# Transformer layer with four token mixers and a gated feed-forward network

A Trainium2 kernel in Tile, and a series of changes to it. Each change is traced through the code, then its result is given.

The kernel feeds normalized tokens to four mixers (`sgu`, `pool`, the windowed attention `swa` and the attention `stick`), projects their joined output in `out_proj`, and runs a feed-forward network in two blocks of `TB = 1024` tokens. Most large products are made on the tensor engine from high and low F32R parts, and the scalar, vector and GpSimd engines do the rest. The mixers and `out_proj` are Python generators: `merge` and `mixed` fix the order in which code is written by advancing one generator at the yields of another. PSUM is shared through the tags "mm", "z" and "tr" with two slots each and "ms" and "acc" with one, while SBUF tiles of `feeda` and `feed` share tags such as "v", "u", "ga" and "gb". Data dependences are ordered by generated semaphores, and a tile takes its slot at its first write, in code order within its tag.

## The inputs

The reference program's inputs, by name, type and shape:

~~~text
x: float32 [1, 2048, 1024]
w_in: float32 [1, 1024, 2048]
w_out: float32 [1, 1024, 1024]
sgu_w: float32 [1, 4, 128, 128]
sgu_b: float32 [1, 4, 128]
pool_w: float32 [1, 4, 64, 64]
pool_scale: float32 [1, 256]
swa_sinks: float32 [1, 4]
rel_bias: float32 [32, 4]
mix_out_gain: float32 [1, 1024]
norm_mix: float32 [1, 1024]
norm_ffn: float32 [1, 1024]
w_gate_up: float32 [1, 1024, 5632]
w_down: float32 [1, 2816, 1024]
norm_final: float32 [1024]
~~~

## The kernel

This version passes the check below. Parts that the changes do not touch are left out, as marked.

~~~python
import math
from contextlib import ExitStack
import numpy as np
import concourse.bass as bass
import concourse.tile as tile
from concourse import mybir
F32 = mybir.dt.float32
F32R = mybir.dt.float32r
AF = mybir.ActivationFunctionType
ALU = mybir.AluOpType
PSUM = bass.MemoryType.PSUM
P = 128
T = 2048
D = 1024
KT = D // P
DFF = 2816
NF = DFF // P
HD = 64
CH = 512
NCH = T // CH
NB = T // P
SUB = 256
NS = T // SUB
EPS = 1e-6
NEG = -1e30
TCKW = dict(schedule_with_timeline_sim=True)
GELU_C = 2.0 * math.sqrt(2.0 / math.pi)
A_U, A_V, B_IN, C_Q, C_K, C_V, D_Q, D_K, D_V = 0, 256, 512, 768, 1024, 1152, 1280, 1536, 1792
def _t5_bucket(dist):
    df = np.maximum(dist, 1).astype(np.float32)
    large = 16 + (np.log(df / np.float32(16)) / np.float32(math.log(8.0)) * np.float32(16)).astype(np.int32)
    return np.where(dist < 16, dist, np.minimum(large, 31))
def _constants():
# ... lines 34 to 43 left out
    c["onehot"] = oh
    c["outside"] = np.where(inside, 0.0, NEG).astype(np.float32)[None, :]
    win = np.array([2, 4, 8, 16])
    inv = np.zeros((P, 2), np.float32)
    head = np.zeros((P, 2, 16), np.float32)
    for g in range(4):
        rows = slice((g % 2) * HD, (g % 2) * HD + HD)
        inv[rows, g // 2] = 1.0 / win[g]
        head[rows, g // 2] = 1.0 / np.minimum(np.arange(16) + 1, win[g])
# ... lines 53 to 55 left out
def _layout(inputs):
# ... lines 57 to 62 left out
    def cols(*ranges):
        return np.concatenate([w[:, :, lo:lo + n] for lo, n in ranges], 2)
# ... lines 65 to 74 left out
    a["norm_ffn"] = f["norm_ffn"]
    a["norm_final"] = f["norm_final"][None, :]
    a["sgu_wT"] = f["sgu_w"][0].transpose(2, 0, 1)
    a["sgu_bT"] = f["sgu_b"][0].T
# ... lines 79 to 85 left out
TB = 1024
NT = TB // P
KS = NCH + 1
ON_G = []
LEAD = 4
R7 = 3.0
MIX = 0.35
def build(nc, tc, A):
    with ExitStack() as top:
        _build(nc, tc, A, top)
def _build(nc, tc, A, top):
    V, S, G = nc.vector, nc.scalar, nc.gpsimd
    def load(out, in_):
        nc.sync.dma_start(out, in_)
    const = top.enter_context(tc.tile_pool(name="const", bufs=1))
    dram = top.enter_context(tc.tile_pool(name="dram", bufs=1, space=bass.MemoryType.DRAM))
    yd = [dram.tile([SUB, D], F32, name=f"yd{s}") for s in range(NS)]
    vd = [dram.tile([CH, 256], F32, name=f"vd{c}") for c in range(NCH)]
    x2d = [dram.tile([CH, D], F32, name=f"x2d{c}") for c in range(NCH)]
    hn = [dram.tile([P, D], F32, name=f"hn{i}") for i in range(NB)]
    biasd = dram.tile([4, P, 384], F32, name="biasd")
    cd = [dram.tile([3, P, SUB], F32, name=f"cd{s}") for s in range(NS)]
    rbcd = [dram.tile([P, SUB], F32, name=f"rbcd{s}") for s in range(NS)]
    gmix = const.tile([P, KT], F32, name="gmix")
    load(gmix, A["norm_mix"])
    mhalf = const.tile([P, 16], F32, name="mhalf")
    G.memset(mhalf, -0.5)
    ident = const.tile([P, P], F32, name="ident")
    ones = const.tile([P, P], F32, name="ones")
    def rstd(out, ss, n, pool):
        k = ss.shape[-1]
        t = pool.tile([P, k], F32, name="rs_t", tag=f"rs{k}", bufs=2)
        V.tensor_scalar(t, ss, 1.0 / n, EPS, op0=ALU.mult, op1=ALU.add)
        G.tensor_tensor(out, t, mhalf[:, :k], op=ALU.pow)
    def normed(pool, x, g, out):
        ss = pool.tile([P, 1], F32, name="fss", tag="fss", bufs=2)
        S.activation(out, x, AF.Square, accum_out=ss)
        r = pool.tile([P, 1], F32, name="fr", tag="fr", bufs=2)
        rstd(r, ss, D, pool)
        V.scalar_tensor_tensor(out, x, r, g, op0=ALU.mult, op1=ALU.mult)
    psum = top.enter_context(tc.tile_pool(name="psum", bufs=2, space=PSUM))
    rx = const.tile([P, NB], F32, name="rx")
    with ExitStack() as ph1:
        c1 = ph1.enter_context(tc.tile_pool(name="c1", bufs=1, side="left"))
        sb = ph1.enter_context(tc.tile_pool(name="sb", bufs=2, side="left"))
        stack = c1.tile([P, HD], F32, name="stack")
        tfix = [c1.tile([P, CH + 1], F32, name=f"tfix{i}") for i in range(2)]
# ... lines 133 to 135 left out
        kstack = [c1.tile([P, KS, CH], F32R, name=f"kstack{h}") for h in range(2)]
        vstack = c1.tile([P, NB, 2, P], F32R, name="vstack")
        spare = []
        def raw_tile(shape, name):
            if spare and name == "wraw":
                tag, n = spare.pop(0)
                return sb.tile(shape, F32, name=name, tag=tag, bufs=n)
            return pp.tile(shape, F32, name=name, tag="raw", bufs=3)
        def stats(s):
            ss = pp.tile([P, 2], F32, name="ss")
# ... lines 146 to 152 left out
            bc = psum.tile([P, CH], F32, name="bc", tag="ms", bufs=1)
            for i in range(2):
                dg = pp.tile([P, P], F32, name="dg", tag="k1")
                V.tensor_scalar(dg, ident, rx[:, 2 * s + i:2 * s + i + 1], None, op0=ALU.mult)
                nc.tensor.matmul(bc[:, i * P:(i + 1) * P], ones, dg, start=True, stop=True)
            rbc = pp.tile([P, SUB], F32, name="rbc", tag="rbc", bufs=2)
# ... lines 159 to 161 left out
        def stored_stats(s):
            rbc = pp.tile([P, SUB], F32, name="rbc", tag="rbc", bufs=2)
            load(rbc, rbcd[s])
            return rbc
        def make_h(s, half, on_v=False):
            tok = slice(s * SUB, (s + 1) * SUB)
            xr = raw_tile([P, 4, SUB], "xr")
            load(xr, A["xT"][half * CH:(half + 1) * CH, tok].rearrange("(k p) t -> p k t", p=P))
            out = []
            for k in (0, 2):
                h = pp.tile([P, 2, 2, SUB], F32R, name="h", tag="h", bufs=6)
                S.copy(h[:, :, 0], xr[:, k:k + 2])
                (V if on_v else G).tensor_tensor(h[:, :, 1], xr[:, k:k + 2], h[:, :, 0].bitcast(F32),
                                                 op=ALU.subtract)
                out.append(h)
            return out
        def split_w(src, name, tag="w", bufs=5, eng=G, k0=0, step=KT):
            _, kt, n = src.shape
            w = (fa if tag == "wv" else pp).tile([P, 2, kt, n], F32R, name=name, tag=tag, bufs=bufs)
            per = min(kt, D // n, step)
            for k in range(0, kt, per):
                raw = raw_tile([P, per, n], "wraw")
                load(raw, src[:, k:k + per])
                g = gmix[:, k0 + k:k0 + k + per].rearrange("p (k o) -> p k o", o=1).broadcast_to([P, per, n])
                V.tensor_tensor(raw, raw, g, op=ALU.mult)
                S.copy(w[:, 0, k:k + per], raw)
                eng.tensor_tensor(w[:, 1, k:k + per], raw, w[:, 0, k:k + per].bitcast(F32), op=ALU.subtract)
            return w
        banks = ["mm", "mm", "z", "z", "tr", "tr"]
        def bank_of():
            return psum.tile([P, CH], F32, name="ps", tag=banks.pop(0) if banks else "mm")
        def proj_cm(h, w):
            ps = bank_of()
            o = ps[:, :SUB]
            for k in range(KT):
                hk = h[k // 2][:, k % 2]
                nc.tensor.matmul(o, w[:, 0, k], hk[:, 0], start=k == 0, stop=False)
                nc.tensor.matmul(o, w[:, 0, k], hk[:, 1], start=False, stop=False)
                nc.tensor.matmul(o, w[:, 1, k], hk[:, 0], start=False, stop=k == KT - 1)
            return o
        def proj_tm(h, w, n, i):
            ps = bank_of()
            o = ps[:, :n]
            t = slice(i * P, (i + 1) * P)
            for k in range(KT):
                hk = h[k // 2][:, k % 2, :, t]
                nc.tensor.matmul(o, hk[:, 0], w(k, 0), start=k == 0, stop=False)
                nc.tensor.matmul(o, hk[:, 0], w(k, 1), start=False, stop=False)
                nc.tensor.matmul(o, hk[:, 1], w(k, 0), start=False, stop=k == KT - 1)
            return o
        def scaled(ps, rbc):
            t = pp.tile([P, SUB], F32, name="sc", tag="k1")
            V.tensor_tensor(t, ps, rbc, op=ALU.mult)
            return t
        def dup_q(t, outs, cols):
            for h in range(2):
                q = outs[h]
                r = slice(h * HD, h * HD + HD)
                o = slice((1 - h) * HD, (1 - h) * HD + HD)
                S.copy(q[r, 0, cols], t[r])
                V.tensor_tensor(q[r, 1, cols], t[r], q[r, 0, cols].bitcast(F32), op=ALU.subtract)
                S.copy(q[o, :, cols], q[r, :, cols].bitcast(F32))
        def stack_k(t, outs):
            for h in range(2):
                r = slice(h * HD, h * HD + HD)
                o = slice((1 - h) * HD, (1 - h) * HD + HD)
                S.copy(outs[h][r], t[r])
                V.tensor_tensor(outs[h][o], t[r], outs[h][r].bitcast(F32), op=ALU.subtract)
        def put_v(b, src, scale=1.0):
            src = src.rearrange("p (h d) -> p h d", h=2)
            S.activation(vstack[:, b, :, 0:HD], src, AF.Copy, scale=scale)
            V.scalar_tensor_tensor(vstack[:, b, :, HD:P], src, scale, vstack[:, b, :, 0:HD].bitcast(F32),
                                   op0=ALU.mult, op1=ALU.subtract)
        def stick(c, pair, q):
            ysb = sb.tile([P, 4, 2, HD], F32, name="ysb", tag="ysb", bufs=1)
            acc = [None, None]
            carry = [[1.0] * 4 for _ in range(2)]
            def weights(h, j, i, out):
                n = P * (i + 1) if j == c else CH
                c0 = CH - n
                z = psum.tile([P, CH], F32, name="z", tag="z")
# ... lines 243 to 249 left out
                w = sb.tile([P, CH], F32, name="s", tag="s", bufs=6)
# ... lines 251 to 255 left out
                pr = sb.tile([P, CH + 1], F32, name="pr", tag="pr", bufs=2)
                V.tensor_tensor_scan(pr[:, c0:][:, ::-1], t[:, c0:][:, ::-1], t[:, c0:][:, ::-1],
                                     carry[h][i], op0=ALU.mult, op1=ALU.bypass)
                if j > 0:
                    carry[h][i] = sb.tile([P, 1], F32, name="cr", tag="cr", bufs=12)
# ... lines 261 to 263 left out
            def turn(h, j, kb, wq):
                lo = kb if j == c else 0
                r = slice(lo * P, CH)
                tr = psum.tile([P, CH], F32, name="tr", tag="tr")
                for i in range(lo, 4):
                    col = (3 - i + kb) * P if j == c else kb * P
                    nc.tensor.transpose(tr[:, i * P:(i + 1) * P], wq[i][:, col:col + P], ident)
                wt = sb.tile([P, 2, CH], F32R, name="wt", tag="wt", bufs=2)
                S.copy(wt[:, 0, r], tr[:, r])
                V.tensor_tensor(wt[:, 1, r], tr[:, r], wt[:, 0, r].bitcast(F32), op=ALU.subtract)
                return h, j, kb, r, wt
            def values(h, j, kb, r, wt):
                vs = vstack[:, 4 * j + kb, h, :]
                first = j == c and kb == 0
                if first:
                    acc[h] = psum.tile([P, CH], F32, name="acc", tag="acc", bufs=1)
                nc.tensor.matmul(acc[h][:, r], vs, wt[:, 0, r], start=first, stop=False)
                nc.tensor.matmul(acc[h][:, r], vs, wt[:, 1, r], start=False, stop=j == 0 and kb == 3)
                if j == 0 and kb == 3:
                    finish(h)
            def finish(h):
                accs = sb.tile([P, CH], F32, name="accs", tag="s", bufs=6)
                S.copy(accs, acc[h])
                yp = psum.tile([P, CH], F32, name="yp", tag="acc", bufs=1)
                for i in range(4):
                    nc.tensor.matmul(yp[:, i * HD:(i + 1) * HD], accs[:, i * P:(i + 1) * P], stack,
                                     start=True, stop=True)
                S.copy(ysb[:, :, h, :], yp[:, :4 * HD].rearrange("p (i d) -> p i d", d=HD))
# ... lines 292 to 312 left out
        def store_y(s, lo, hi, tile_):
            load(yd[s][:, lo:hi].rearrange("(b p) d -> p b d", p=P), tile_)
        def make_bias():
# ... lines 316 to 320 left out
            for h in range(4):
                V.tensor_copy(lh, rb[:, h:h + 1].broadcast_to([32, P]))
                bp = psum.tile([P, CH], F32, name="bp", tag="ms", bufs=1)
                nc.tensor.matmul(bp[:, :384], lh, oh, start=True, stop=True)
                bs = raw_tile([P, 384], "bs")
                V.tensor_tensor(bs, bp[:, :384], om, op=ALU.add)
                load(biasd[h], bs)
        def mixer_c():
            sinks = fa.tile([P, 4], F32, name="sinks", bufs=1)
            load(sinks, A["swa_sinks"].broadcast_to([P, 4]))
            block = fa.tile([P, 24 * 256], F32, name="block", tag="wv", bufs=1)
# ... lines 332 to 336 left out
            ck = fa.tile([P, 2, P + SUB], F32R, name="ck", tag="v", bufs=1)
            for h in range(4):
                flat = biasd[h].rearrange("p j -> (p j)")
                load(bias[:, h, :], flat[127:127 + P * 383].rearrange("(p j) -> p j", j=383)[:, :256])
            def bank(name):
                tag, n = {"z": ("z", 2), "trc": ("ms", 1), "o": ("mm", 2)}[name]
                return psum.tile([P, CH], F32, name=name, tag=tag, bufs=n)
            def both_halves(rows):
                n, w = rows.shape
                return rows.rearrange("(o d) t -> o d t", o=1).broadcast_to([2, n, w])
            def swa(s):
                if s > 0:
                    V.tensor_copy(ck[:, :, 0:P], ck[:, :, SUB:].bitcast(F32))
                kr = fa.tile([P, 2, SUB], F32, name="kr", tag="ga")
# ... lines 351 to 355 left out
                for g in range(2):
                    qr = fa.tile([P, 2, SUB], F32, name="qr", tag="ga")
# ... lines 358 to 360 left out
                    for hd in range(2):
                        q.append(fa.tile([P, 2, SUB], F32R, name="cq", tag="gb"))
                        S.copy(q[hd][:, 0], qr[:, hd])
                        G.tensor_tensor(q[hd][:, 1], qr[:, hd], q[hd][:, 0].bitcast(F32), op=ALU.subtract)
                    for i in range(2):
                        lo = P if s == 0 and i == 0 else 0
                        z = bank("z")
                        zv = z.rearrange("p (h k) -> p h k", h=2)
                        for hd in range(2):
                            for u in range(2):
                                nc.tensor.matmul(zv[:, hd, lo:], q[hd][:, u, i * P:(i + 1) * P],
                                                 ck[:, g, i * P + lo:i * P + 256], start=u == 0, stop=u == 1)
                        V.scalar_tensor_tensor(lg[:, i, 2 * g:2 * g + 2, lo:], zv[:, :, lo:], 0.125,
                                               bias[:, 2 * g:2 * g + 2, lo:], op0=ALU.mult, op1=ALU.add)
                        if lo:
                            V.memset(lg[:, i, 2 * g:2 * g + 2, :lo], NEG)
# ... lines 377 to 381 left out
                nm = fa.tile([P, 2, 4], F32, name="nm", tag="nm")
# ... lines 383 to 385 left out
                es = fa.tile([P, 2, 4], F32, name="es", tag="es")
                V.tensor_tensor(es, sk, nm, op=ALU.subtract)
                V.tensor_scalar(nm, nm, -1.0, None, op0=ALU.mult)
                S.activation(es, es, AF.Exp)
                su = fa.tile([P, 2, 4], F32, name="su", tag="su")
                for i in range(2):
                    for hd in range(4):
                        S.activation(lg[:, i, hd, :], lg[:, i, hd, :], AF.Exp, bias=nm[:, i, hd:hd + 1],
                                     accum_out=su[:, i, hd:hd + 1])
                V.tensor_tensor(su, su, es, op=ALU.add)
                V.reciprocal(su, su)
                for i in range(2):
                    b = 2 * s + i
                    blocks = [1] if b == 0 else [0, 1]
                    r = slice(blocks[0] * P, 256)
                    o = bank("o")
                    for g in range(2):
                        tr = bank("trc")
                        trv = tr.rearrange("p (h k) -> p h k", h=2)
                        for hd in range(2):
                            for u in blocks:
                                nc.tensor.transpose(trv[:, hd, u * P:(u + 1) * P],
                                                    lg[:, i, 2 * g + hd, u * P:(u + 1) * P], ident)
                        S.copy(et[:, :, r], trv[:, :, r])
                        for hd in range(2):
                            for u in blocks:
                                nc.tensor.matmul(o[:, (2 * g + hd) * HD:(2 * g + hd + 1) * HD],
                                                 et[:, hd, u * P:(u + 1) * P], cv[:, i + u, g * HD:(g + 1) * HD],
                                                 start=u == blocks[0], stop=u == 1)
                    ob = o[:, :256].rearrange("p (h d) -> p h d", h=4)
                    sb_ = su[:, i, :].rearrange("p (h o) -> p h o", o=1).broadcast_to([P, 4, HD])
                    V.tensor_tensor(lg[:, i, 0].rearrange("p (h d) -> p h d", h=4), ob, sb_, op=ALU.mult)
                    yield 1.8
                store_y(s, 512, 768, lg[:, :, 0])
            return swa
        def mixer_a():
            sgw = pp.tile([P, 4, P], F32, name="sgw", tag="cw", bufs=1)
            load(sgw, A["sgu_wT"])
            G.affine_select(out=sgw, in_=sgw, pattern=[[0, 4], [1, P]], compare_op=ALU.is_ge, fill=0.0, base=0,
                            channel_multiplier=-1)
            sgb = pp.tile([P, 4], F32, name="sgb", bufs=1)
            load(sgb, A["sgu_bT"])
            def gelu(ps, r):
                xs = fa.tile([P, 512], F32, name="xs", tag="ga")
                S.activation(xs, ps, AF.Copy, scale=r)
                q = fa.tile([P, 512], F32, name="gq", tag="gb")
                G.tensor_tensor(q, xs, xs, op=ALU.mult)
                V.tensor_scalar(q, q, 0.044715, 1.0, op0=ALU.mult, op1=ALU.add)
                G.tensor_tensor(q, q, xs, op=ALU.mult)
                S.activation(q, q, AF.Sigmoid, scale=GELU_C)
                G.tensor_tensor(q, q, xs, op=ALU.mult)
                return q
            def sgu(s, h, w):
                u = pp.tile([P, 2, 256], F32, name="u", tag="u", bufs=1)
                v = fa.tile([P, 2, 256], F32, name="v", tag="v", bufs=1)
                for i in range(2):
                    ps = proj_tm(h, w, 512, i)
                    yield 5.2
                    g = gelu(ps, rx[:, 2 * s + i:2 * s + i + 1])
                    V.tensor_copy(u[:, i, :], g[:, 0:256])
                    gv = g[:, 256:].rearrange("p (h d) -> p h d", h=4)
                    mu = pp.tile([P, 4], F32, name="mu", tag="mu")
                    V.tensor_reduce(mu, gv, axis=mybir.AxisListType.X, op=ALU.add)
                    V.tensor_scalar(mu, mu, -1.0 / HD, None, op0=ALU.mult)
                    mb = mu.rearrange("p (h o) -> p h o", o=1).broadcast_to([P, 4, HD])
                    V.tensor_tensor(gv, gv, mb, op=ALU.add)
                    sq = pp.tile([P, 256], F32, name="sq", tag="k1")
                    G.tensor_tensor(sq, g[:, 256:], g[:, 256:], op=ALU.mult)
                    vs = pp.tile([P, 4], F32, name="vs", tag="vs")
                    V.tensor_reduce(vs, sq.rearrange("p (h d) -> p h d", h=4), axis=mybir.AxisListType.X, op=ALU.add)
                    rv = pp.tile([P, 4], F32, name="rv", tag="rv")
                    rstd(rv, vs, HD, pp)
                    rb = rv.rearrange("p (h o) -> p h o", o=1).broadcast_to([P, 4, HD])
                    V.tensor_tensor(v[:, i, :].rearrange("p (h d) -> p h d", h=4), gv, rb, op=ALU.mult)
                yield 0.0
                for hd in range(4):
                    r = slice(hd * HD, (hd + 1) * HD)
                    m = psum.tile([P, CH], F32, name="m", tag="ms", bufs=1)
                    mv = m[:, :P].rearrange("p (i d) -> p i d", i=2)
                    nc.tensor.matmul(mv, sgw[:, hd, :], v[:, :, r], start=True, stop=True)
                    V.scalar_tensor_tensor(u[:, :, r], mv, sgb[:, hd:hd + 1], u[:, :, r], op0=ALU.add, op1=ALU.mult)
                store_y(s, 0, 256, u)
            return sgu
        def mixer_b():
            poolw = pp.tile([P, 2, P], F32, name="poolw", bufs=1)
# ... lines 471 to 474 left out
            pscale = pp.tile([P, 2 * P], F32, name="pscale", tag="k1")
            load(pscale, A["pool_scale"].broadcast_to([P, 256]))
            V.tensor_tensor(poolw, poolw, pscale.rearrange("p (t d) -> p t d", t=2), op=ALU.mult)
            pinv = pp.tile([P, 2], F32, name="pinv", bufs=1)
            load(pinv, A["c_inv"])
            phead = pp.tile([P, 2, 16], F32, name="phead", bufs=1)
            load(phead, A["c_head"])
            hist = [pp.tile([P, 16], F32, name=f"hist{t}", bufs=1) for t in range(2)]
            for t in range(2):
                V.memset(hist[t], 0.0)
            def pool(s, h, ws, rbc):
                yb = pp.tile([P, 2, 256], F32, name="yb", tag="u", bufs=1)
                W = SUB + 16
                for t in range(2):
                    ps = proj_cm(h, ws[t])
                    yield 2.6
                    xs = fa.tile([P, W], F32, name="pxs", tag="ga")
                    V.tensor_copy(xs[:, 0:16], hist[t])
                    V.tensor_tensor(xs[:, 16:], ps, rbc, op=ALU.mult)
                    if s < NS - 1:
                        V.tensor_copy(hist[t], xs[:, SUB:])
                    cur = xs
                    sums = []
                    for step in ([1, 2] if t == 0 else [1, 2, 4, 8]):
                        nx = fa.tile([P, W], F32, name="pnx", tag="v" if step == 4 else "gb", bufs=1 if step == 4 else 2)
                        lo = 2 * step - 1
                        V.tensor_tensor(nx[:, lo:], cur[:, lo:], cur[:, lo - step:W - step], op=ALU.add)
                        sums.append(nx)
                        cur = nx
                    pl = pp.tile([P, SUB], F32, name="pl", tag="k1")
                    for half, sm in ((0, sums[-2]), (1, sums[-1])):
                        r = slice(half * HD, half * HD + HD)
                        V.scalar_tensor_tensor(pl[r], sm[r, 16:], pinv[r, t:t + 1], xs[r, 16:],
                                               op0=ALU.mult, op1=ALU.subtract)
                        if s == 0:
                            V.tensor_tensor(pl[r, :16], sm[r, 16:32], phead[r, t, :], op=ALU.mult)
                            V.tensor_tensor(pl[r, :16], pl[r, :16], xs[r, 16:32], op=ALU.subtract)
                    o = psum.tile([P, CH], F32, name="po", tag="ms", bufs=1)
                    for i in range(2):
                        nc.tensor.matmul(o[:, i * P:(i + 1) * P], pl[:, i * P:(i + 1) * P], poolw[:, t, :],
                                         start=True, stop=True)
                    S.copy(yb[:, :, t * P:(t + 1) * P], o[:, :SUB].rearrange("p (i d) -> p i d", i=2))
                store_y(s, 256, 512, yb)
            return pool
        def load_wo(ring):
            gout = ring.tile([P, KT], F32, name="gout", bufs=1)
            load(gout, A["mix_out_gain"])
            for k in range(KT):
                raw = ring.tile([P, D], F32, name="oraw", tag="raw", bufs=2)
                load(raw, A["w_out"][k * P:(k + 1) * P, :])
                w = ring.tile([P, 2, D], F32R, name="wo", tag="w")
                S.activation(w[:, 0], raw, AF.Copy, scale=gout[:, k:k + 1])
                V.scalar_tensor_tensor(w[:, 1], raw, gout[:, k:k + 1], w[:, 0].bitcast(F32),
                                       op0=ALU.mult, op1=ALU.subtract)
                wo.append(w)
                yield
        def turned(src, dst, bank):
            tag, n = bank
            tr = psum.tile([P, CH], F32, name="ytr", tag=tag, bufs=n)
            for k in range(4):
                nc.tensor.transpose(tr[:, k * P:(k + 1) * P], src[:, k * P:(k + 1) * P], ident)
            trv = tr.rearrange("p (k t) -> p k t", k=4)
            S.copy(dst[:, :, 0, :], trv)
            V.tensor_tensor(dst[:, :, 1, :], trv, dst[:, :, 0, :].bitcast(F32), op=ALU.subtract)
        def fill_h(pool, i, b, banks):
            x = pool.tile([P, D], F32, name="h2", tag="h2")
            load(x, hn[b])
            for half in range(2):
                turned(x[:, half * CH:(half + 1) * CH], hT[:, half * 4:half * 4 + 4, :, i * P:(i + 1) * P], banks[half])
        def out_proj(op, wo, gffn, yT_tile):
            def normed_y(b, half):
                y = op.tile([P, CH], F32, name="y", tag="y", bufs=4)
                load(y, yd[b // 2][(b % 2) * P:(b % 2 + 1) * P, half * CH:(half + 1) * CH])
                ss = op.tile([P, 2], F32, name="oss", tag="oss")
                for m in range(2):
                    junk = op.tile([P, 256], F32, name="junk", tag="junk", bufs=1)
                    S.activation(junk, y[:, m * 256:(m + 1) * 256], AF.Square, accum_out=ss[:, m:m + 1])
                r = op.tile([P, 2], F32, name="orr", tag="orr")
                rstd(r, ss, 256, op)
                for m in range(2):
                    V.tensor_scalar(y[:, m * 256:(m + 1) * 256], y[:, m * 256:(m + 1) * 256], r[:, m:m + 1], None,
                                    op0=ALU.mult)
                return y
            def turned_y(b, y):
                yT = yT_tile(b)
                turned(y, yT, ("tr", 2))
                return yT
            def product(ps, n, yT, half):
                cs = slice(n * CH, (n + 1) * CH)
                for k in range(4):
                    w = wo[half * 4 + k]
                    first, last = half == 0 and k == 0, half == 1 and k == 3
                    nc.tensor.matmul(ps, yT[:, k, 0, :], w[:, 0, cs], start=first, stop=False)
                    nc.tensor.matmul(ps, yT[:, k, 0, :], w[:, 1, cs], start=False, stop=False)
                    nc.tensor.matmul(ps, yT[:, k, 1, :], w[:, 0, cs], start=False, stop=last)
            def bank():
                return psum.tile([P, CH], F32, name="ops", tag="mm")
            yield -1
            ready = [normed_y(0, half) for half in range(2)]
            for b in range(NB):
                held = b == NB - 4
                if not held and b % 2 == 1 and b + 1 < NB:
                    yield -1 - (b + 1) // 2
                xr = op.tile([P, D], F32, name="xres", tag="xres", bufs=1)
                load(xr, A["x"][b * P:(b + 1) * P, :])
                yT = [turned_y(b, ready[0])]
                if held:
                    yield -NS
                    pss = [bank() for _ in range(2)]
                    for n in range(2):
                        product(pss[n], n, yT[0], 0)
                    yield None
                    yT.append(turned_y(b, normed_y(b, 1)))
                else:
                    yT.append(turned_y(b, ready[1]))
                ready = [normed_y(b + 1, half) for half in range(1 if b == NB - 5 else 2)] if b + 1 < NB else None
                yield 0.9
                for n in range(2):
                    ps = pss[n] if held else bank()
                    for half in range(held, 2):
                        product(ps, n, yT[half], half)
                    V.tensor_tensor(xr[:, n * CH:(n + 1) * CH], ps, xr[:, n * CH:(n + 1) * CH], op=ALU.add)
                    yield 5.5
                load(x2d[b // 4][(b % 4) * P:(b % 4 + 1) * P, :], xr)
                if b < NT:
                    ss = op.tile([P, 2], F32, name="oss", tag="oss")
                    for n in range(2):
                        junk = op.tile([P, CH], F32, name="junk", tag="y", bufs=4)
                        S.activation(junk, xr[:, n * CH:(n + 1) * CH], AF.Square, accum_out=ss[:, n:n + 1])
                    V.tensor_tensor(ss[:, 0:1], ss[:, 0:1], ss[:, 1:2], op=ALU.add)
                    r = op.tile([P, 1], F32, name="xrs", tag="xrs")
                    rstd(r, ss[:, 0:1], D, op)
                    V.scalar_tensor_tensor(xr, xr, r, gffn, op0=ALU.mult, op1=ALU.mult)
                    load(hn[b], xr)
        def new_q():
            return [sb.tile([P, 2, CH], F32R, name="dq", tag="dq", bufs=4) for _ in range(2)]
        def merge(main, fill, ratio):
            due = 0.0
            for cost in main:
                due += cost * ratio
                while due > 0:
                    got = next(fill, None)
                    if got is None:
                        due = -1e9
                    else:
                        due -= got
        def tokens(s):
            return slice(s * SUB, (s + 1) * SUB), slice((s % 2) * SUB, (s % 2 + 1) * SUB)
        fps = ExitStack()
        fas = ExitStack()
        fa = fas.enter_context(tc.tile_pool(name="feeda", bufs=2, side="left", reuse_waits="tile"))
        pp = fps.enter_context(tc.tile_pool(name="feed", bufs=2, side="right", reuse_waits="tile"))
        q, vts = {}, {}
        done = [0]
        def attend(swa):
            late = iter(())
            for s in range(NS):
                now = swa(s)
                for cost in now:
                    yield cost
                    if cost == 0.0:
                        break
                yield from late
                done[0] = s
                late = now
            yield from late
            done[0] = NS
        def keys_queries(n, s, h, rbc, w_k, w_q):
            half = slice((s % 2) * SUB, (s % 2 + 1) * SUB)
            stack_k(scaled(proj_cm(h, w_k), rbc), [k[:, n % KS, half] for k in kstack])
            yield 2.6
            dup_q(scaled(proj_cm(h, w_q), rbc), q[n], half)
            yield 2.6
        def feed():
# ... lines 649 to 661 left out
            for s in range(NS):
# ... lines 663 to 676 left out
                vt = fa.tile([P, 2, 256], F32, name="vt", tag="vt", bufs=1)
                for i in range(2):
                    ps = proj_tm(h, lambda k, u: w_v[:, u, k], 384, i)
                    r = rx[:, 2 * s + i:2 * s + i + 1]
                    put_v(2 * s + i, ps[:, 0:P], r)
                    S.activation(vt[:, i, :], ps[:, P:], AF.Copy, scale=r)
                    yield 3.9
                load(vd[c][half, :].rearrange("(b p) d -> p b d", p=P), vt)
                if s == NS - 1:
                    w_a = [split_w(A["w_a"][:, 0:6], "w_a", "wv", 1)]
                for g in range(3):
                    if g < 2:
                        st = pp.tile([P, g + 1, SUB], F32, name="st", tag=("k1", "u")[g], bufs=2 - g)
                    V.tensor_tensor(st[:, max(g - 1, 0)], proj_cm(h, w_c[g]), rbc, op=ALU.mult)
                    yield 2.6
                    if g != 1:
                        load(cd[s][g - g // 2:g + 1].rearrange("g p t -> p g t"), st)
                h = nh + make_h((s + 1) % NS, 1)
                if s == 3:
                    make_bias()
            w_b = [split_w(A["w_cm"][2 + t], f"w_b{t}") for t in range(2)]
            w_a.append(split_w(A["w_a"][:, 6:8], "w_a", k0=6))
            sgu = mixer_a()
            pool = mixer_b()
            def wa(k, u):
                return w_a[k // 6][:, u, k % 6]
            def load_v(c):
                vts[c] = fa.tile([P, 4, P], F32, name="vt", tag="vt", bufs=1)
                load(vts[c], vd[c][:, 0:P].rearrange("(b p) d -> p b d", p=P))
            for s in range(NS):
                c = s // 2
                if s % 2 == 0:
                    yield ("chunk", NCH + c)
                    q[NCH + c] = new_q()
                    load_v(c)
                rbc = stored_stats(s)
                if s + 1 < NS:
                    nh = make_h(s + 1, 0)
                    yield 0.5
                last = s == NS - 1
                if not last:
                    yield from keys_queries(NCH + c, s, h, rbc, w_k1, w_q1)
                gate = sgu(s, h, wa)
                for cost in gate:
                    yield cost
                    if cost == 0.0:
                        break
                yield from gate
                yield from pool(s, h, w_b, rbc)
                if last:
                    sw.append(attend(mixer_c()))
                    for cost in keys_queries(NCH + c, s, h, rbc, w_k1, w_q1):
                        yield cost
                        for _ in range(LEAD):
                            yield next(sw[0])
                if not last:
                    h = nh + make_h(s + 1, 1)
        sw = []
        source = feed()
        reached = [0]
        def upto(limit):
            while reached[0] < limit:
                got = next(source, None)
                if got is None:
                    return
                if isinstance(got, tuple):
                    reached[0] = got[1]
                else:
                    yield got
        ratios = (38 / 10.8, 38 / 21.6, 38 / 32.4, 42 / 43.2, 42 / 10.8, 42 / 21.6, 42 / 32.4, R7)
        for n in range(2 * NCH):
            c, pair = n % NCH, n // NCH
            for _ in upto(n + 1):
                pass
            if pair:
                for i in range(4):
                    put_v(4 * c + i, vts[c][:, i, :])
            if n < 2 * NCH - 1:
                merge(stick(c, pair, q[n]), upto(n + 2), ratios[n])
        for _ in upto(99):
            pass
        fps.close()
        ring = top.enter_context(tc.tile_pool(name="ring", bufs=8, side="right", reuse_waits="tile"))
        out = ExitStack()
        p3 = out.enter_context(tc.tile_pool(name="ph3", bufs=2, side="right", reuse_waits="tile"))
        gf = sb.tile([P, D], F32, name="gf", tag="dq", bufs=4)
        load(gf, A["norm_ffn"].broadcast_to([P, D]))
        wo = []
        late_pool = []
        def yT_tile(b):
            if b <= NB - 4:
                return ring.tile([P, 4, 2, P], F32R, name="yT", tag="raw", bufs=2)
            return late_pool[0].tile([P, 4, 2, P], F32R, name="yT", tag="yT", bufs=4)
        def mixed():
            for _ in load_wo(ring):
                for _ in range(4):
                    yield next(sw[0])
            for cost in out_proj(p3, wo, gf, yT_tile):
                if cost is None:
                    yield None
                elif cost < 0:
                    while done[0] < -cost:
                        yield next(sw[0])
                else:
# ... lines 781 to 787 left out
        def before_hold():
            for cost in tail:
                if cost is None:
                    held[0] = 1
                    return
                yield cost
# ... lines 794 to 803 left out
        fh = top.enter_context(tc.tile_pool(name="fh", bufs=1, side="left", reuse_waits="tile"))
        hT = fh.tile([P, KT, 2, TB], F32R, name="hT", tag="hT")
        gffn = fh.tile([P, D], F32, name="gffn", tag="g")
        load(gffn, A["norm_ffn"].broadcast_to([P, D]))
        with tc.tile_pool(name="ph4", bufs=2, side="left", reuse_waits="tile") as p4:
# ... lines 809 to 820 left out
    with ExitStack() as ph4:
        fp = ph4.enter_context(tc.tile_pool(name="fp", bufs=2, side="left", reuse_waits="tile"))
        def fsplit(src):
            raw = ring.tile([P, D], F32, name="fraw", tag="raw", bufs=2)
            load(raw, src)
            w = ring.tile([P, 2, D], F32R, name="fw", tag="w")
            S.copy(w[:, 0], raw)
            G.tensor_tensor(w[:, 1], raw, w[:, 0].bitcast(F32), op=ALU.subtract)
            return w
        def row_rstd(x):
            ss = fp.tile([P, 2], F32, name="fss", tag="fss")
            junk = fp.tile([P, CH], F32, name="junk", tag="sg")
            for half in range(2):
                S.activation(junk, x[:, half * CH:(half + 1) * CH], AF.Square, accum_out=ss[:, half:half + 1])
            V.tensor_tensor(ss[:, 0:1], ss[:, 0:1], ss[:, 1:2], op=ALU.add)
            r = fp.tile([P, 1], F32, name="fr", tag="fr")
            rstd(r, ss[:, 0:1], D, fp)
            return r
        def next_x(i):
            b = NT + i
            rows = x2d[b // 4][(b % 4) * P:(b % 4 + 1) * P, :]
            x = fp.tile([P, D], F32, name="h2", tag="h2")
            load(x, rows)
            r = row_rstd(x)
            V.scalar_tensor_tensor(x, x, r, gffn, op0=ALU.mult, op1=ALU.mult)
            load(hn[b], x)
        for blk in range(T // TB):
            xa = []
            acts = []
            for f in range(NF):
                ws = [fsplit(A["w_gu"][f, :, u].rearrange("p k m -> p (k m)")) for u in range(2)]
                pss = [[psum.tile([P, CH], F32, name="gu", tag=("mm", "z")[u]) for _ in range(2)] for u in range(2)]
                def gate_up(u, ns):
                    for k in range(KT):
                        sl = slice(k * P, (k + 1) * P)
                        for wi, hi in ((0, 0), (0, 1), (1, 0)):
                            for n in ns:
                                nc.tensor.matmul(pss[u][n], ws[u][:, wi, sl], hT[:, k, hi, n * CH:(n + 1) * CH],
                                                 start=k == 0 and wi == 0 and hi == 0, stop=k == KT - 1 and wi == 1)
# ... lines 860 to 866 left out
                if f == 0:
                    for b in range(blk * NT, (blk + 1) * NT):
                        x = fp.tile([P, D], F32, name="xa", tag="xa", bufs=NT)
# ... lines 870 to 873 left out
                a = [fp.tile([P, 2, CH], F32R, name="act", tag="act", bufs=5) for _ in range(2)]
                for n in range(2):
                    sg = fp.tile([P, CH], F32, name="sg", tag="sg")
# ... lines 877 to 882 left out
                if len(acts) == 2 or f == NF - 1:
                    for i in range(NT):
                        t = slice((i % 4) * P, (i % 4 + 1) * P)
                        for n in range(2):
                            cs = slice(n * CH, (n + 1) * CH)
                            ps = psum.tile([P, CH], F32, name="dn", tag="tr")
# ... lines 889 to 896 left out
            if blk == 0:
                gfin = fh.tile([P, D], F32, name="gfin", tag="g")
# ... lines 899 to 903 left out
def kernel(**inputs):
    import concourse.bacc as bacc
    from concourse.bass_utils import run_bass_kernel_spmd
    arrays = _layout(inputs)
    nc = bacc.Bacc("TRN2", target_bir_lowering=False, num_devices=1)
    A = {n: nc.dram_tensor("in_" + n, v.shape, mybir.dt.from_np(v.dtype), kind="ExternalInput").ap()
         for n, v in arrays.items()}
    A["out"] = nc.dram_tensor("out_0", (T, D), F32, kind="ExternalOutput").ap()
    with tile.TileContext(nc, **TCKW) as tc:
        build(nc, tc, A)
    r = run_bass_kernel_spmd(nc, [{"in_" + n: v for n, v in arrays.items()}], core_ids=[0])
    return r.results[0]["out_0"].reshape(1, T, D)
~~~

## The check

Each version is built for the chip and then run in the instruction-level simulator with its race detector on. The run must end, and the outputs must be finite and agree with the reference within bounds. A version can fail by a data race (a PSUM bank conflict among them), a semaphore race, a deadlock, NaN or inf, wrong values, a read of memory that it has not written, or a refusal by the build. The simulator fills memory that was never written with NaN and refuses most reads of bytes that still belong to an earlier tile. Tile gives a tile its slot at its first write; tiles of one tag take their slots in the order in which the code first writes them, while other ready work may be reordered; a deadlock over slots is found when the kernel is built.

## Change 1, to the kernel above

This one passes the check and is taken as given; a later change starts from it.

~~~diff
--- before.py
+++ after.py
@@ -415,7 +415,6 @@
                     ob = o[:, :256].rearrange("p (h d) -> p h d", h=4)
                     sb_ = su[:, i, :].rearrange("p (h o) -> p h o", o=1).broadcast_to([P, 4, HD])
                     V.tensor_tensor(lg[:, i, 0].rearrange("p (h d) -> p h d", h=4), ob, sb_, op=ALU.mult)
-                    yield 1.8
                 store_y(s, 512, 768, lg[:, :, 0])
             return swa
         def mixer_a():
~~~

## Change 2, to the kernel above

~~~diff
--- before.py
+++ after.py
@@ -87,7 +87,7 @@
 NT = TB // P
 KS = NCH + 1
 ON_G = []
-LEAD = 4
+LEAD = 8
 R7 = 3.0
 MIX = 0.35
 def build(nc, tc, A):
@@ -721,14 +721,14 @@
                     yield cost
                     if cost == 0.0:
                         break
+                if last:
+                    sw.append(attend(mixer_c()))
+                    yield from keys_queries(NCH + c, s, h, rbc, w_k1, w_q1)
+                    yield from gate
+                    for _ in range(LEAD):
+                        yield next(sw[0])
                 yield from gate
                 yield from pool(s, h, w_b, rbc)
-                if last:
-                    sw.append(attend(mixer_c()))
-                    for cost in keys_queries(NCH + c, s, h, rbc, w_k1, w_q1):
-                        yield cost
-                        for _ in range(LEAD):
-                            yield next(sw[0])
                 if not last:
                     h = nh + make_h(s + 1, 1)
         sw = []
~~~

The change raises `LEAD` to 8 and, for the last `s`, starts `mixer_c`, runs `keys_queries`, finishes `gate` and takes `LEAD` steps of `sw[0]` before `pool`. Two things are to be checked: whether `block` is first written in tag "wv" only after the last read of `w_a`, and whether `pnx` of `pool` can get the "v" slot once `ck` has been written.

`block` has tag "wv" with one slot, which the first part of `w_a` holds. `proj_tm(h, w, 512, i)` reads that part for both `i` before `sgu` reaches `yield 0.0`, and `mixer_c` is called for `s` = 7 after that break. No read of `w_a` is left, so `block` gets the slot.

`ck` and the `pnx` of `step == 4` share the one slot of "v". `yield from gate` ends the reads of `v`, and the eight steps of `sw[0]` then start `swa(0)`, which writes `ck`. That one tile is read up to `swa(7)`. Eight steps do not reach it, since `swa(0)` to `swa(5)` alone give twelve `yield 1.8`.

So `pnx` waits for code written after `pool`. That code needs `qr` in "ga", with two slots. `pxs` holds one until the `pl` instructions read `sums[-2]`, the waiting `pnx`. A `qr` holds the other: it is read into `cq` tiles of "gb", which come behind the `step == 8` `pnx`, whose `cur` is the waiting `pnx`. The next `qr` gets no slot, so `ck` is never released.

Verdict: it deadlocks.

Result: the version deadlocked.

~~~text
DeadlockException: Deadlock detected!
Tile pnx_7434 (needed by I-7435, InstTensorTensor from kernel.py::501) is waiting for a slot of tag 'v' of pool 'feeda' (bufs=1); all of that tag's slots are held by ck_7089.
Tile qr_7625 (needed by I-7626, InstDMACopy from kernel.py::99) is waiting for a slot of tag 'ga' of pool 'feeda' (bufs=2); all of that tag's slots are held by pxs_7427, qr_7604.
If the tiles on a line above must be live at the same time, raise bufs= for their tag or give some of them another tag.
  line 912, in kernel: with tile.TileContext(nc, **TCKW) as tc:
~~~

## Change 3, on top of change 1

~~~diff
--- before.py
+++ after.py
@@ -87,7 +87,7 @@
 NT = TB // P
 KS = NCH + 1
 ON_G = []
-LEAD = 4
+LEAD = 8
 R7 = 3.0
 MIX = 0.35
 def build(nc, tc, A):
@@ -407,11 +407,13 @@
                                 nc.tensor.transpose(trv[:, hd, u * P:(u + 1) * P],
                                                     lg[:, i, 2 * g + hd, u * P:(u + 1) * P], ident)
                         S.copy(et[:, :, r], trv[:, :, r])
+                        yield 0.45
                         for hd in range(2):
                             for u in blocks:
                                 nc.tensor.matmul(o[:, (2 * g + hd) * HD:(2 * g + hd + 1) * HD],
                                                  et[:, hd, u * P:(u + 1) * P], cv[:, i + u, g * HD:(g + 1) * HD],
                                                  start=u == blocks[0], stop=u == 1)
+                        yield 0.45
                     ob = o[:, :256].rearrange("p (h d) -> p h d", h=4)
                     sb_ = su[:, i, :].rearrange("p (h o) -> p h o", o=1).broadcast_to([P, 4, HD])
                     V.tensor_tensor(lg[:, i, 0].rearrange("p (h d) -> p h d", h=4), ob, sb_, op=ALU.mult)
@@ -541,59 +543,53 @@
             for half in range(2):
                 turned(x[:, half * CH:(half + 1) * CH], hT[:, half * 4:half * 4 + 4, :, i * P:(i + 1) * P], banks[half])
         def out_proj(op, wo, gffn, yT_tile):
-            def normed_y(b, half):
+            def prepare(b, half):
                 y = op.tile([P, CH], F32, name="y", tag="y", bufs=4)
                 load(y, yd[b // 2][(b % 2) * P:(b % 2 + 1) * P, half * CH:(half + 1) * CH])
+                yT = yT_tile(b)
                 ss = op.tile([P, 2], F32, name="oss", tag="oss")
                 for m in range(2):
-                    junk = op.tile([P, 256], F32, name="junk", tag="junk", bufs=1)
-                    S.activation(junk, y[:, m * 256:(m + 1) * 256], AF.Square, accum_out=ss[:, m:m + 1])
+                    S.activation(yT[:, 2 * m:2 * m + 2, 0, :], y[:, m * 256:(m + 1) * 256].rearrange("p (k t) -> p k t", k=2),
+                                 AF.Square, accum_out=ss[:, m:m + 1])
                 r = op.tile([P, 2], F32, name="orr", tag="orr")
                 rstd(r, ss, 256, op)
                 for m in range(2):
                     V.tensor_scalar(y[:, m * 256:(m + 1) * 256], y[:, m * 256:(m + 1) * 256], r[:, m:m + 1], None,
                                     op0=ALU.mult)
-                return y
-            def turned_y(b, y):
-                yT = yT_tile(b)
                 turned(y, yT, ("tr", 2))
                 return yT
-            def product(ps, n, yT, half):
-                cs = slice(n * CH, (n + 1) * CH)
-                for k in range(4):
-                    w = wo[half * 4 + k]
-                    first, last = half == 0 and k == 0, half == 1 and k == 3
-                    nc.tensor.matmul(ps, yT[:, k, 0, :], w[:, 0, cs], start=first, stop=False)
-                    nc.tensor.matmul(ps, yT[:, k, 0, :], w[:, 1, cs], start=False, stop=False)
-                    nc.tensor.matmul(ps, yT[:, k, 1, :], w[:, 0, cs], start=False, stop=last)
-            def bank():
-                return psum.tile([P, CH], F32, name="ops", tag="mm")
-            yield -1
-            ready = [normed_y(0, half) for half in range(2)]
-            for b in range(NB):
-                held = b == NB - 4
-                if not held and b % 2 == 1 and b + 1 < NB:
-                    yield -1 - (b + 1) // 2
+            def start(b):
                 xr = op.tile([P, D], F32, name="xres", tag="xres", bufs=1)
                 load(xr, A["x"][b * P:(b + 1) * P, :])
-                yT = [turned_y(b, ready[0])]
-                if held:
-                    yield -NS
-                    pss = [bank() for _ in range(2)]
-                    for n in range(2):
-                        product(pss[n], n, yT[0], 0)
+                return xr
+            def half_k(b, pss, yT, half):
+                for n in range(2):
+                    cs = slice(n * CH, (n + 1) * CH)
+                    for k in range(4):
+                        w = wo[half * 4 + k]
+                        first, last = half == 0 and k == 0, half == 1 and k == 3
+                        nc.tensor.matmul(pss[n], yT[:, k, 0, :], w[:, 0, cs], start=first, stop=False)
+                        nc.tensor.matmul(pss[n], yT[:, k, 0, :], w[:, 1, cs], start=False, stop=False)
+                        nc.tensor.matmul(pss[n], yT[:, k, 1, :], w[:, 0, cs], start=False, stop=last)
+                    yield 2.75
+            yield -1
+            y0 = prepare(0, 0)
+            for b in range(NB):
+                pss = [psum.tile([P, CH], F32, name="ops", tag="mm") for _ in range(2)]
+                xr = start(b)
+                yield from half_k(b, pss, y0, 0)
+                if b == NB - 4:
                     yield None
-                    yT.append(turned_y(b, normed_y(b, 1)))
-                else:
-                    yT.append(turned_y(b, ready[1]))
-                ready = [normed_y(b + 1, half) for half in range(1 if b == NB - 5 else 2)] if b + 1 < NB else None
-                yield 0.9
+                y1 = prepare(b, 1)
+                yield 0.45
+                if b + 1 < NB:
+                    if (b + 1) % 2 == 0:
+                        yield -1 - (b + 1) // 2
+                    y0 = prepare(b + 1, 0)
+                    yield 0.45
+                yield from half_k(b, pss, y1, 1)
                 for n in range(2):
-                    ps = pss[n] if held else bank()
-                    for half in range(held, 2):
-                        product(ps, n, yT[half], half)
-                    V.tensor_tensor(xr[:, n * CH:(n + 1) * CH], ps, xr[:, n * CH:(n + 1) * CH], op=ALU.add)
-                    yield 5.5
+                    V.tensor_tensor(xr[:, n * CH:(n + 1) * CH], pss[n], xr[:, n * CH:(n + 1) * CH], op=ALU.add)
                 load(x2d[b // 4][(b % 4) * P:(b % 4 + 1) * P, :], xr)
                 if b < NT:
                     ss = op.tile([P, 2], F32, name="oss", tag="oss")
@@ -720,14 +716,14 @@
                     yield cost
                     if cost == 0.0:
                         break
-                yield from gate
-                yield from pool(s, h, w_b, rbc)
                 if last:
                     sw.append(attend(mixer_c()))
-                    for cost in keys_queries(NCH + c, s, h, rbc, w_k1, w_q1):
-                        yield cost
-                        for _ in range(LEAD):
-                            yield next(sw[0])
+                    yield from keys_queries(NCH + c, s, h, rbc, w_k1, w_q1)
+                    yield from gate
+                    for _ in range(LEAD):
+                        yield next(sw[0])
+                yield from pool(s, h, w_b, rbc)
+                yield from gate
                 if not last:
                     h = nh + make_h(s + 1, 1)
         sw = []
~~~

The change adds yields to `swa`, rebuilds `out_proj` around `prepare` and `half_k`, raises `LEAD`, and starts `mixer_c` before the last `pool`. Two things are to be checked: whether `pnx` of `pool` can take the "v" slot that `ck` shares, and whether `pss` and `o`, both held across yields in tag "mm", are released without waiting on each other.

`pnx` of `step == 4` shares the one "v" slot with `v` of `sgu`, and `yb` shares the one "u" slot with `u`. The `yield from gate` ahead of `pool` stands under `if last:`, so for `s` = 0 to 6 the rest of `gate` is written after `pool`. At `s` = 0, `gate` stops at `yield 0.0` with `v` and `u` written and still to be read.

At `t` = 0, `po` takes the single "ms" slot until the `S.copy` into `yb`. `yb` waits for `u`, which `store_y(s, 0, 256, u)` releases after four `m` tiles. Each `m` stands in "ms" behind both `po` tiles, so the circle is closed. At `t` = 1, `pnx` waits for `v`, which only the `m` matmuls release. At `s` = 7, `pnx` also stands behind `ck`, a second fault, but `s` = 0 comes first.

In "mm", `o` ends with the product into `lg` and needs no later "mm" tile. `pss` ends after `half_k(b, pss, y1, 1)`, whose `swa` rows the negative yields put ahead of it. That place holds.

Verdict: it deadlocks.

Result: the version deadlocked.

~~~text
DeadlockException: Deadlock detected!
Tile block_7088 (needed by I-7090, InstDMACopy from kernel.py::99) is waiting for a slot of tag 'wv' of pool 'feeda' (bufs=1); all of that tag's slots are held by w_a_3141.
Tile h_4578 (needed by I-4579, InstTensorCopy from kernel.py::173) is waiting for a slot of tag 'h' (without tag= or offset=, a tile's tag is its name) of pool 'feed' (bufs=6); all of that tag's slots are held by h_3345, h_3348, h_3992, h_3995, h_4002, h_4005.
Tile xr_5006 (needed by I-5007, InstDMACopy from kernel.py::99) is waiting for a slot of tag 'raw' of pool 'feed' (bufs=3); all of that tag's slots are held by xr_4576, xr_4612, xr_4996.
[cut]
~~~

## Change 4, to the kernel above

~~~diff
--- before.py
+++ after.py
@@ -339,7 +339,7 @@
                 flat = biasd[h].rearrange("p j -> (p j)")
                 load(bias[:, h, :], flat[127:127 + P * 383].rearrange("(p j) -> p j", j=383)[:, :256])
             def bank(name):
-                tag, n = {"z": ("z", 2), "trc": ("ms", 1), "o": ("mm", 2)}[name]
+                tag, n = {"z": ("mm", 2), "trc": ("ms", 1), "o": ("mm", 2)}[name]
                 return psum.tile([P, CH], F32, name=name, tag=tag, bufs=n)
             def both_halves(rows):
                 n, w = rows.shape
~~~

The change makes `bank("z")` in `mixer_c` take its PSUM tile from tag "mm" instead of tag "z", with two slots still. Two things are to be checked: whether each `z`, `o`, projection and `ops` tile in "mm" is released without needing a later "mm" tile, and whether no `z` of `swa` remains to be written while `pss` holds both slots.

A `z` is allocated, written by four matmuls and read by `V.scalar_tensor_tensor` into `lg` with no yield between, and each `o` is read into `lg` before `yield 1.8`. In `keys_queries`, `scaled` reads each projection before the yield. Outside the held block, `out_proj` adds `ps` into `xr` before `yield 5.5`. The projections that `sgu` and `pool` keep over a yield are read before `sw.append(attend(mixer_c()))`. So at each step of `sw[0]` outside the held block no "mm" tile has a read to come, and two slots are enough. `stick` keeps tag "z", so PSUM still needs 2 + 2 + 2 + 1 + 1 = 8 banks, the number in the Trainium skill ("PSUM — Partial Sum Buffer").

`pss` holds both slots from the first `product` at `b` = 12 until its two adds. `yield -NS` stands ahead of it, and `mixed` turns this into `while done[0] < -cost:`, left only with `done[0]` at 8. `attend` sets that value after its last `yield from late`, when all eight `swa` have ended. No `z` of `swa` remains to be written, and `pss` itself waits for `yT` from "tr" banks.

Verdict: it passes the check.

Result: the version passed the check.
